# A change to a kernel

A Trainium2 kernel in Tile. Each change is traced through the code before it is run; then its result is given, and at the end why.

## The inputs

From the reference program:

~~~python
D_MODEL = 1024
BATCH = 1
SEQ = 512
DEPTH = 1
HEAD_DIM = 64
GROUP_WIDTH = D_MODEL // 4
MIX_WIDTH = 4 * GROUP_WIDTH
N_GROUP_HEADS = GROUP_WIDTH // HEAD_DIM
SHORT_CONV_K = 3
DSWA_CONFIGS = ((128, 1), (512, 4), (2048, 16))
POOL_WINDOWS = (2, 4, 8, 16)
POOL_GROUP = GROUP_WIDTH // len(POOL_WINDOWS)
ROPE_THETA = 500000.0
ROPE_DIM = HEAD_DIM // 4
Q_BLOCK = 128
MEM_LEN = 256
XA_HEADS = 4
XA_HEAD_DIM = D_MODEL // XA_HEADS
D_FF = ((8 * D_MODEL // 3 + 127) // 128) * 128
FFN_CONV_K = 3
RMS_EPS = 1e-6
NEG_INF = -1e30
FORGET_BIAS_INIT = 3.0
N_IN = 3 * GROUP_WIDTH + 3 * GROUP_WIDTH + 3 * GROUP_WIDTH + N_GROUP_HEADS + GROUP_WIDTH
kernel_name = "hybrid_parallel_heads_conv_dilated_fox_pool"
_drawn_inputs = setup_inputs
def setup_inputs(seed: int = 0) -> dict:
    key = jax.random.key(seed)
    ks = jax.random.split(key, 24)
    f32 = jnp.float32
    nrm = lambda k, shape, s: jax.random.normal(k, shape, f32) * s
    L, D, G = DEPTH, D_MODEL, GROUP_WIDTH
    x = jax.random.normal(ks[0], (BATCH, SEQ, D), f32)
    mem = jax.random.normal(ks[1], (BATCH, MEM_LEN, D), f32)
    offset = jax.random.randint(ks[2], (BATCH, 1), 0, 1024, dtype=jnp.int32)
    positions = (jnp.arange(SEQ, dtype=jnp.int32)[None, :] + offset).astype(jnp.int32)
    return {
        "x": x,
        "mem": mem,
        "positions": positions,
        "g_mix": 1.0 + nrm(ks[3], (L, D), 0.02),
        "w_in": nrm(ks[4], (L, D, N_IN), D ** -0.5),
        "b_forget": FORGET_BIAS_INIT + nrm(ks[5], (L, N_GROUP_HEADS), 0.1),
        "w_sconv": nrm(ks[6], (L, SHORT_CONV_K, G), SHORT_CONV_K ** -0.5),
        "w_pool": nrm(ks[7], (L, len(POOL_WINDOWS), POOL_GROUP, POOL_GROUP), POOL_GROUP ** -0.5),
        "pool_scale": 1.0 + nrm(ks[8], (L, G), 0.02),
        "w_out": nrm(ks[9], (L, MIX_WIDTH, D), MIX_WIDTH ** -0.5),
        "g_xa": 1.0 + nrm(ks[10], (L, D), 0.02),
        "g_mem": 1.0 + nrm(ks[11], (L, D), 0.02),
        "w_xq": nrm(ks[12], (L, D, D), D ** -0.5),
        "w_xkv": nrm(ks[13], (L, D, 2 * D), D ** -0.5),
        "w_xo": nrm(ks[14], (L, D, D), D ** -0.5),
        "g_ffn": 1.0 + nrm(ks[15], (L, D), 0.02),
        "w_up": nrm(ks[16], (L, D, 2 * D_FF), D ** -0.5),
        "w_ffconv": nrm(ks[17], (L, FFN_CONV_K, 2 * D_FF), FFN_CONV_K ** -0.5),
        "w_down": nrm(ks[18], (L, D_FF, D), D_FF ** -0.5),
        "g_final": 1.0 + nrm(ks[19], (D,), 0.02),
    }
def setup_inputs(seed=0):
    import zlib
    import numpy as np
    out = dict(_drawn_inputs(seed))
    spreads = {}
    factors = {'g_mix': 3.281,
     'b_forget': 64.0,
     'pool_scale': 7.327,
     'g_xa': 8.0,
     'g_mem': 8.0,
     'g_ffn': 16.771,
     'g_final': 8.083}
    for name, (base, spread) in spreads.items():
        noise = np.random.default_rng([zlib.crc32(name.encode()), seed]).standard_normal(out[name].shape)
        drawn = base * np.exp(spread * noise) if base else spread * noise
        out[name] = __import__('jax').numpy.asarray(drawn.astype(out[name].dtype))
    for name, factor in factors.items():
        out[name] = (out[name] * factor).astype(out[name].dtype)
    return out
~~~

## The kernel

This version passes the check below. Parts that the changes do not touch are left out, as marked.

~~~python
import math
from contextlib import ExitStack
import numpy as np
import concourse.bass as bass
import concourse.tile as tile
from concourse import mybir
from concourse._compat import with_exitstack
from concourse.masks import make_identity
F32 = mybir.dt.float32
F32R = mybir.dt.float32r
I32 = mybir.dt.int32
AF = mybir.ActivationFunctionType
ALU = mybir.AluOpType
AX = mybir.AxisListType
P = 128
S = 512
D = 1024
KC = D // P
NB = S // P
G = 256
M = 256
DFF = 2816
NJ = DFF // P
HD = 64
EPS = 1e-6
NEG = -1e30
ROPE_DIM = 16
ROPE_THETA = 500000.0
SWA = ((128, 1), (512, 4), (2048, 16))
WINDOWS = (2, 4, 8, 16)
TWO_PI_PARTS = (6.28125, float(np.float32(0.00193500518798828125)), float(np.float32(2 * math.pi - 6.28125 - 0.00193500518798828125)))
ROUND = 12582912.0
# ... lines 33 to 41 stand in the diff
        count += (delta >= 0) & (delta <= window) & (delta % dil == 0)
    c[:, 1 : 1 + S] = np.where(count > 0, np.log(np.maximum(count, 1).astype(np.float64)), NEG).astype(np.float32)
    for t in range(2):
        for half in range(2):
            w = WINDOWS[2 * t + half]
            rows = slice(half * HD, (half + 1) * HD)
            c[rows, 1 + S + t] = 1.0 / w
            c[rows, 3 + S + 16 * t : 3 + S + 16 * t + 16] = 1.0 / np.minimum(np.arange(16) + 1, w)
    return c
@with_exitstack
def trunk(ctx: ExitStack, tc: tile.TileContext, x, mem, positions, g_mix, w_in, b_forget, w_sconv, w_pool,
          pool_scale, w_out, g_xa, g_mem, w_xq, w_xkv, w_xo, g_ffn, w_up, w_ffconv, w_down, g_final, cst, out):
# ... lines 54 to 60 stand in the diff
    dp = ctx.enter_context(tc.tile_pool(name="dp", bufs=1, space=bass.MemoryType.DRAM))
    BANKS = {"gm": 4, "sc": 2, "tr": 1, "po": 1}
    def ps(name, tag="gm"):
        return pp.tile([P, 512], F32, tag=tag, name=name, bufs=BANKS[tag])
    def act4(name, dtype=F32, shape=(2, 512)):
        return ap.tile([P, *shape], dtype, tag="act", name=name)
    def tmp(name, dtype=F32):
        return tp.tile([P, 512], dtype, tag="tmp", name=name)
    def small(name, w):
        return sp.tile([P, w], F32, tag=f"s{w}", name=name)
    def flat(t):
# ... lines 72 to 96 stand in the diff
                l = act4(f"{name}_lo{i}", F32R, (per, width))
                self.hi += [h[:, j, :] for j in range(per)]
                self.lo += [l[:, j, :] for j in range(per)]
        def fill(self, c, src, scale=None):
            if scale is None:
                nc.scalar.copy(self.hi[c], src)
                nc.vector.tensor_tensor(self.lo[c], src, f(self.hi[c]), op=ALU.subtract)
            else:
# ... lines 105 to 113 stand in the diff
                return False
        return True
    def chain(gens):
        for g in gens:
            yield from g
    def pair_gemm(src, parts, name, done, width=512, ks=None, tag="gm"):
        p_ = [ps(f"p_{name}{j}", tag) for j in range(2)]
        ks = ks or list(range(KC))
        for half in range(2):
            part = ks[4 * half : 4 * half + 4]
            k0 = min(part)
            hi, lo = load_split(src[k0 * P : (k0 + 4) * P], f"{name}_{half}")
            for n, k in enumerate(part):
                for j in range(2):
                    cs = slice(j * P, (j + 1) * P)
                    mm3(p_[j][:, :width], hi[:, k - k0, cs], lo[:, k - k0, cs], parts.hi[k], parts.lo[k], k == ks[0], k == ks[-1])
                if n % 2:
# ... lines 131 to 148 stand in the diff
            done(b, p_[b])
    rows0 = cp.tile([8, P], F32, name="rows0")
    nc.scalar.dma_start(rows0, g_mix.rearrange("l (c p) -> (l c) p", p=P))
    ident = cp.tile([P, P], F32, name="ident")
    make_identity(nc, ident)
    ones = cp.tile([P, P], F32, name="ones")
# ... lines 155 to 165 stand in the diff
        nc.gpsimd.dma_start(rows1[8 * i : 8 * i + 8, :], v.rearrange("l (c p) -> (l c) p", p=P))
    nc.gpsimd.dma_start(rows1[24:30, :], w_sconv.rearrange("l k (c p) -> (l k c) p", p=P))
    nc.gpsimd.dma_start(rows1[30:32, :], pool_scale.rearrange("l (c p) -> (l c) p", p=P))
    cc = cp.tile([P, 1 + S + 2 + 32], F32, name="cc")
    nc.gpsimd.dma_start(cc, cst)
    freq = cc[:, 0:1]
# ... lines 172 to 179 stand in the diff
    nc.gpsimd.memset(tri, 1.0)
    nc.gpsimd.affine_select(out=tri, in_=tri, compare_op=ALU.is_ge, fill=0.0, base=0, pattern=[[1, P]], channel_multiplier=-1)
    wpl = cp.tile([P, 2, P], F32, name="wpl")
    nc.gpsimd.memset(wpl, 0.0)
# ... lines 184 to 191 stand in the diff
        s = small(f"s_{name}", n)
        nc.scalar.activation(s, v, AF.Sqrt)
        r = small(f"r_{name}", n)
        nc.vector.reciprocal(r, s)
        t = small(f"t_{name}", n)
        nc.vector.tensor_tensor(t, r, r, op=ALU.mult)
        nc.vector.tensor_tensor(t, t, v, op=ALU.mult)
        nc.vector.tensor_scalar(t, t, -0.5, 1.5, op0=ALU.mult, op1=ALU.add)
        r2 = cp.tile([P, n], F32, name=f"r_{name}")
        nc.vector.tensor_tensor(r2, r, t, op=ALU.mult)
        return r2
    def row_broadcast(r, name, tag):
        pb = ps(f"pb_{name}", tag)
        for b in range(NB):
            dg = tmp(f"dg_{name}{b}")[:, :P]
            nc.vector.tensor_scalar(dg, ident, r[:, b : b + 1], None, op0=ALU.mult)
            nc.tensor.matmul(pb[:, b * P : (b + 1) * P], ones, dg, start=True, stop=True)
        rb = cp.tile([P, S], F32, tag="rb", name=f"rb_{name}", bufs=1)
        nc.scalar.copy(rb, pb)
# ... lines 211 to 216 left out
    xT = [xT[c // 2][:, c % 2, :] for c in range(KC)]
    xg = Parts("xg", KC)
    p_hc = [ps(f"p_hc{j}") for j in range(4)]
    ssx = cp.tile([P, 4, 4], F32, name="ssx")
    for c in range(KC):
        pt = ps(f"pt_x{c}", ("sc", "sc", "tr")[c % 3])
        for b in range(NB):
            nc.tensor.transpose(pt[:, b * P : (b + 1) * P], x_cols[c // 2][:, b, (c % 2) * P : (c % 2) * P + P], ident)
        xg.fill(c, pt, gmix[:, c : c + 1])
        nc.vector.tensor_copy(xT[c], pt)
        hi, lo = first_w[c // 2]
        for j in range(4):
            cs = slice(j * P, (j + 1) * P)
            mm3(p_hc[j], hi[:, c % 2, cs], lo[:, c % 2, cs], xg.hi[c], xg.lo[c], c == 0, c == KC - 1)
    for i in range(4):
        for b in range(NB):
            junk = tmp(f"junk_x{i}{b}")
            nc.scalar.activation(junk[:, :256], x_cols[i][:, b, :], AF.Square, accum_out=ssx[:, b, i : i + 1])
    ss = small("ss_x", 4)
# ... lines 236 to 241 stand in the diff
    nc.vector.tensor_copy(vec, pv[:, 0:32])
    vg = {"xa": vec[:, 0:8], "mem": vec[:, 8:16], "ffn": vec[:, 16:24]}
    scw = vec[:, 24:30]
    pscale = vec[:, 30:32]
    y = Parts("y", KC)
    conv = []
    for j in range(2):
        h = tmp(f"ch{j}")
        nc.vector.tensor_tensor(h, p_hc[j], rb_x, op=ALU.mult)
        u = tmp(f"cc{j}")
        nc.vector.tensor_tensor(u, p_hc[2 + j], rb_x, op=ALU.mult)
        nc.gpsimd.tensor_tensor(u, u, h, op=ALU.mult)
        o = tmp(f"co{j}")
        nc.scalar.activation(o, u, AF.Copy, scale=scw[:, 4 + j : 5 + j])
        nc.vector.scalar_tensor_tensor(o[:, 1:], u[:, : S - 1], scw[:, 2 + j : 3 + j], o[:, 1:], op0=ALU.mult, op1=ALU.add)
        nc.vector.scalar_tensor_tensor(o[:, 2:], u[:, : S - 2], scw[:, j : j + 1], o[:, 2:], op0=ALU.mult, op1=ALU.add)
        conv.append(o)
    def gate_done(j, p_):
        t = tmp(f"cb{j}")
# ... lines 261 to 288 stand in the diff
        t = qkv[nm] = act4(f"{nm}T")
        def done(j, p_):
            plain = tmp(f"{nm}{j}")
            nc.vector.scalar_tensor_tensor(plain, p_, scale, rb_x, op0=ALU.mult, op1=ALU.mult)
            sh = tmp(f"{nm}s{j}")
            nc.vector.stream_shuffle(sh, plain, swap)
            nc.vector.tensor_tensor(sh, sh, sin, op=ALU.mult)
            nc.gpsimd.tensor_tensor(t[:, j, :], plain, cos, op=ALU.mult)
            nc.vector.tensor_tensor(t[:, j, :], t[:, j, :], sh, op=ALU.add)
        return pair_gemm(W[:, c0 : c0 + G], xg, nm, done)
    def plain_pair(nm, c0, scale):
        t = qkv[nm] = act4(f"{nm}T")
        def done(j, p_):
            nc.vector.scalar_tensor_tensor(t[:, j, :], p_, scale, rb_x, op0=ALU.mult, op1=ALU.mult)
        return pair_gemm(W[:, c0 : c0 + G], xg, nm, done)
    def value_tokens(nm, c0):
        t = qkv[nm] = act4(nm, shape=(4, 256))
        def done(b, p_):
            nc.scalar.activation(t[:, b, :], p_[:, :G], AF.Copy, scale=r_x[:, b : b + 1])
        return token_gemm(W[:, c0 : c0 + G], xg, NB, nm, done)
    fox = {}
    def fox_values(c0):
        t = qkv["fv"] = act4("fv", shape=(4, 256))
        fg = small("fg", 16)
        def done(b, p_):
            nc.scalar.activation(t[:, b, :], p_[:, :G], AF.Copy, scale=r_x[:, b : b + 1])
# ... lines 315 to 321 stand in the diff
        nc.scalar.activation(fe, fe, AF.Exp)
        fu = small("fu", 16)
        nc.vector.tensor_scalar(fu, fe, 1.0, None, op0=ALU.add)
        fl = small("fl", 16)
        nc.scalar.activation(fl, fu, AF.Ln)
        fd = small("fd", 16)
        nc.vector.tensor_scalar(fd, fu, -1.0, None, op0=ALU.add)
        nc.vector.tensor_tensor(fd, fe, fd, op=ALU.subtract)
        nc.vector.reciprocal(fu, fu)
        nc.vector.tensor_tensor(fd, fd, fu, op=ALU.mult)
        nc.vector.tensor_tensor(fl, fl, fd, op=ALU.add)
        lf = small("lf", 16)
        nc.vector.scalar_tensor_tensor(lf, fg, 0.0, fl, op0=ALU.min, op1=ALU.subtract)
        before = small("before", 16)
# ... lines 336 to 347 stand in the diff
        nc.vector.tensor_copy(crow[:4], pr[:4, :])
        cd = dp.tile([4, S], F32, name="cd")
        nc.gpsimd.dma_start(cd, crow[:4])
        ck = [act4(f"ck{i}") for i in range(2)]
        fox["ck"] = [ck[h // 2][:, h % 2, :] for h in range(4)]
        for h in range(4):
            nc.gpsimd.dma_start(fox["ck"][h], cd[h : h + 1, :].to_broadcast([P, S]))
    def fox_bias(h, i):
        w = (i + 1) * P
        d = tmp(f"fb{h}{i}")
        nc.gpsimd.tensor_scalar(d[:, :w], fox["ck"][h][:, :w], -1.0, fox["cq"][:, 4 * i + h : 4 * i + h + 1], op0=ALU.mult, op1=ALU.add)
        nc.gpsimd.affine_select(out=d[:, i * P : w], in_=d[:, i * P : w], compare_op=ALU.is_ge, fill=NEG, base=0, pattern=[[-1, P]], channel_multiplier=1)
        return d[:, :w]
    def pool_done(t, p_):
        pn = tmp(f"pn{t}")
        nc.vector.tensor_tensor(pn, p_, rb_x, op=ALU.mult)
        cur = pn
        for lvl in range(2 + 2 * t):
            sh = 1 << lvl
            nxt = tmp(f"pool{t}{lvl}")
            rows = slice(0, P) if lvl < 1 + 2 * t else slice(HD, P)
            if lvl == 1 + 2 * t:
                nc.vector.tensor_copy(nxt[:HD], cur[:HD])
            nc.vector.tensor_copy(nxt[rows, :sh], cur[rows, :sh])
            nc.vector.tensor_tensor(nxt[rows, sh:], cur[rows, sh:], cur[rows, : S - sh], op=ALU.add)
            cur = nxt
        z = tmp(f"z{t}")
        nc.vector.tensor_tensor(z[:, :16], cur[:, :16], invc[:, 16 * t : 16 * t + 16], op=ALU.mult)
        nc.vector.tensor_tensor(z[:, :16], z[:, :16], pn[:, :16], op=ALU.subtract)
        nc.vector.scalar_tensor_tensor(z[:, 16:], cur[:, 16:], invw[:, t : t + 1], pn[:, 16:], op0=ALU.mult, op1=ALU.subtract)
        pool_z.append(z)
    pool_z = []
    def pool_out():
        for t in range(2):
            pz = ps(f"pz{t}")
            nc.tensor.matmul(pz, wpl[:, t, :], pool_z[t], start=True, stop=True)
# ... lines 384 to 409 stand in the diff
        kT = mem_["kT"] = Parts("kT", KC, M)
        for g in range(4):
            yield from pair_gemm(WK[:, g * 256 : g * 256 + 256], mem_["mg"], f"xk{g}", lambda j, p_, g=g: kT.fill(2 * g + j, p_[:, :M]), width=M)
    def mem_values():
        vm_hi = mem_["vh"] = [flat(act4(f"vm_hi{b}", F32R)) for b in range(2)]
        vm_lo = mem_["vl"] = [flat(act4(f"vm_lo{b}", F32R)) for b in range(2)]
# ... lines 416 to 423 stand in the diff
    def attention(name, first, bias_of, rest, share):
        q, k, v = (qkv[name + c] for c in "qkv")
        steps = [(pair, i) for pair in range(2) for i in range(NB)]
        es = {}
        def scores(pair, i):
            w = (i + 1) * P
            for hh in range(2):
                r = slice(hh * HD, hh * HD + HD)
                h = 2 * pair + hh
                psc = ps(f"psc_{name}{h}{i}", "sc")
                nc.tensor.matmul(psc[:, :w], q[r, pair, i * P : w], k[r, pair, :w], start=True, stop=True)
                e = es[h, i] = tmp(f"e_{name}{h}{i}")
                nm = small(f"nm_{name}{h}{i}", 1)
                nc.vector.tensor_tensor_reduce(e[:, :w], psc[:, :w], bias_of(h, i), scale=-1.0, scalar=3.0e38, op0=ALU.add, op1=ALU.min, accum_out=nm)
                den = small(f"den_{name}{h}{i}", 1)
                nc.scalar.activation(e[:, :w], e[:, :w], AF.Exp, bias=nm, scale=-1.0, accum_out=den)
                rd = small(f"rd_{name}{h}{i}", 1)
                nc.vector.reciprocal(rd, den)
                nc.vector.tensor_scalar(e[:, :w], e[:, :w], rd, None, op0=ALU.mult)
        def values(pair, i, po):
            w = (i + 1) * P
            eTs = []
            for hh in range(2):
                h = 2 * pair + hh
                e = es.pop((h, i))
                ptp = ps(f"ptp_{name}{h}{i}", "tr")
                for j in range(i + 1):
                    nc.tensor.transpose(ptp[:, j * P : (j + 1) * P], e[:, j * P : (j + 1) * P], ident)
                eT = tmp(f"eT_{name}{h}{i}")
                nc.scalar.copy(eT[:, :w], ptp[:, :w])
                eTs.append(eT)
            for j in range(i + 1):
                for hh in range(2):
                    h = 2 * pair + hh
                    r = slice(hh * HD, hh * HD + HD)
                    nc.tensor.matmul(po[r, i * P : w], v[:, j, h * HD : h * HD + HD], eTs[hh][:, j * P : (j + 1) * P], start=j == 0, stop=j == i)
        scores(*steps[0])
        po = None
        for n, (pair, i) in enumerate(steps):
            pump(rest, share[0])
            if n + 1 < len(steps):
                scores(*steps[n + 1])
            pump(rest, share[1])
            if i == 0:
                po = ps(f"po_{name}{pair}", "po")
# ... lines 469 to 490 stand in the diff
            self.name, self.h = name, res
            self.hg = Parts(f"{name}g", KC)
            self.acc = acc = tmp(f"acc_{name}")
            self.pairs = []
            for pair in range(4):
                def done(j, p_, pair=pair):
                    c = 2 * pair + j
                    nc.vector.tensor_tensor(res[c], p_, res[c], op=ALU.add)
                    self.hg.fill(c, res[c], g[:, c : c + 1])
                    if c == 0:
                        nc.scalar.activation(acc, res[c], AF.Square)
                    else:
                        sq = tmp(f"sq_{name}{c}")
                        nc.scalar.activation(sq, res[c], AF.Square)
                        nc.gpsimd.tensor_tensor(acc, acc, sq, op=ALU.add)
                self.pairs.append(pair_gemm(Wp[:, pair * 256 : pair * 256 + 256], parts, f"{name}{pair}", done, ks=ks))
        def norm(self):
            pst = ps(f"pst_{self.name}", "po")
            for b in range(NB):
                nc.tensor.matmul(pst[:, b : b + 1], self.acc[:, b * P : (b + 1) * P], ones[:, 0:1], start=True, stop=True)
            return rsqrt_small(pst[:, :4], self.name, 4)
    h1 = Project(w_out[0], y, xT, "h1", vg["xa"], [0, 1, 2, 3, 6, 7, 4, 5])
    for g in h1.pairs:
        pump(g, 99)
    kT, vm_hi, vm_lo = mem_["kT"], mem_["vh"], mem_["vl"]
    yx = Parts("yx", KC)
    qx, ex = {}, {}
    def xq_head(h):
        q = qx[h] = Parts(f"qx{h}", 2)
# ... lines 520 to 526 stand in the diff
                b = 2 * b2 + bb
                t = slice(b * P, (b + 1) * P)
# ... lines 529 to 553 stand in the diff
            cs = slice(c * P, (c + 1) * P)
            p_ = ps(f"p_xo{c}")
            for mc in range(2):
                mm3(p_, vm_hi[mc][:, cs], vm_lo[mc][:, cs], eT.hi[mc], eT.lo[mc], mc == 0, mc == 1)
            yx.fill(c, p_)
    xq_head(0)
    r1 = h1.norm()
    r1s = cp.tile([P, 4], F32, name="r1s")
    nc.vector.tensor_scalar(r1s, r1, 256.0 ** -0.5, None, op0=ALU.mult)
    nr1s = cp.tile([P, 4], F32, name="nr1s")
    nc.vector.tensor_scalar(nr1s, r1s, -1.0, None, op0=ALU.mult)
# ... lines 565 to 570 left out
    xscores(2)
    xvalues(1)
    xscores(3)
    xvalues(2)
    h2 = Project(w_xo[0], yx, h1.h, "h2", vg["ffn"], list(range(KC)))
    pump(h2.pairs[0], 3)
# ... lines 577 to 582 stand in the diff
    fcw = cp.tile([P, 3, 44], F32, name="fcw")
    nc.vector.tensor_copy(fcw.rearrange("p k c -> p (k c)"), pv2[:, 0:132])
    SPLIT_EARLY = 14
    au = {}
    au_hi, au_lo = {}, {}
    def split_tiles(i):
        h, l = act4(f"au_hi{i}", F32R), act4(f"au_lo{i}", F32R)
        for j in range(2):
            au_hi[2 * i + j], au_lo[2 * i + j] = h[:, j, :], l[:, j, :]
    def split_au(c, src):
        nc.scalar.copy(au_hi[c], src)
        nc.vector.tensor_tensor(au_lo[c], src, f(au_hi[c]), op=ALU.subtract)
    ff = {}
    def conv3(p_, t, name):
        u = tmp(f"u_{name}")
        nc.vector.tensor_tensor(u, p_, ff["rb"], op=ALU.mult)
        o = tmp(f"uo_{name}")
        nc.scalar.activation(o, u, AF.Copy, scale=fcw[:, 2, t : t + 1])
        nc.vector.scalar_tensor_tensor(o[:, 1:], u[:, : S - 1], fcw[:, 1, t : t + 1], o[:, 1:], op0=ALU.mult, op1=ALU.add)
        nc.vector.scalar_tensor_tensor(o[:, 2:], u[:, : S - 2], fcw[:, 0, t : t + 1], o[:, 2:], op0=ALU.mult, op1=ALU.add)
        return o
    def a_done(i):
        return lambda j, p_: ff.update({("a", 2 * i + j): conv3(p_, 2 * i + j, f"a{2 * i + j}")})
    def g_done(i):
        def d(j, p_):
            c = 2 * i + j
            o = conv3(p_, NJ + c, f"g{c}")
            sg = tmp(f"sg{c}")
            nc.scalar.activation(sg, o, AF.Silu)
            if c < SPLIT_EARLY:
                if j == 0:
                    split_tiles(i)
                prod = tmp(f"prod{c}")
                nc.gpsimd.tensor_tensor(prod, ff.pop(("a", c)), sg, op=ALU.mult)
                split_au(c, prod)
            else:
                if j == 0:
# ... lines 620 to 625 stand in the diff
        gg = pair_gemm(Wu[:, DFF + i * 256 : DFF + i * 256 + 256], h2.hg, f"upg{i}", g_done(i))
        if i == 0:
            pump(ga, 4)
# ... lines 629 to 644 stand in the diff
            split_au(2 * i + j, au[i][:, j, :])
    gfin = flat(act4("gfin"))
    nc.gpsimd.dma_start(gfin, g_final.rearrange("(o d) -> o d", o=1).to_broadcast([P, D]))
    eps = cp.tile([P, 1], F32, name="eps")
    nc.vector.memset(eps, EPS)
    ss0 = cp.tile([P, 4], F32, name="ss0")
    ss1 = cp.tile([P, 4], F32, name="ss1")
    v0 = cp.tile([P, 4], F32, name="v0")
    for half in range(2):
        cs = slice(half * 512, half * 512 + 512)
        acc = [ps(f"p_dn{half}{b}", ("sc", "sc", "tr", "po")[b] if half == 0 else "gm") for b in range(NB)]
        last = 3 if half else 1
        units = [[i] for i in range(NJ // 2 - last)] + [list(range(NJ // 2 - last, NJ // 2))]
        for unit in units:
            parts = [load_split(w_down[0][i * 256 : i * 256 + 256, cs], f"dn{half}{i}") for i in unit]
            for b in range(NB):
                t = slice(b * P, (b + 1) * P)
                for n, i in enumerate(unit):
                    hi, lo = parts[n]
# ... lines 664 to 668 left out
        for b in range(NB):
            o = h2t[b][:, cs]
            nc.vector.tensor_tensor(o, acc[b], o, op=ALU.add)
            junk = tmp(f"junk_o{b}{half}")
# ... lines 673 to 687 left out
            first = tmp(f"first{b}")
# ... lines 689 to 695 left out
_OUT = (1, S, D)
def kernel(**inputs):
# ... lines 698 to 701 left out
    for name in _INS:
        a = np.ascontiguousarray(inputs[name])
        arrays[f"in_{name}_dram"] = a
        args.append(nc.dram_tensor(f"in_{name}_dram", a.shape, mybir.dt.from_np(a.dtype), kind="ExternalInput").ap())
    c = constants()
    arrays["cst_dram"] = c
    args.append(nc.dram_tensor("cst_dram", c.shape, F32, kind="ExternalInput").ap())
    args.append(nc.dram_tensor("out_dram", _OUT, F32, kind="ExternalOutput").ap())
# ... lines 710 to 713 left out
~~~

## The check

Each version is built for the chip and then run in the instruction-level simulator with its race detector on. The run must end, and the outputs must be finite and agree with the reference within bounds. A version can fail by a data race, a semaphore race, a deadlock, NaN or inf, wrong values, a read of memory that it has not written, or a refusal by the build. The simulator fills memory that was never written with NaN and refuses most reads of bytes that still belong to an earlier tile. Tile gives a tile its slot at its first write; tiles of one tag take their slots in the order in which the code first writes them, while other ready work may be reordered; a deadlock over slots is found when the kernel is built.

## Change 1, to the kernel above

~~~diff
--- before.py
+++ after.py
@@ -33,9 +33,7 @@
 def constants():
     c = np.zeros((P, 1 + S + 2 + 32), np.float32)
     freq = (ROPE_THETA ** (-np.arange(0, ROPE_DIM, 2, dtype=np.float64) / ROPE_DIM)).astype(np.float32)
-    for base in (0, HD):
-        c[base : base + 8, 0] = -freq
-        c[base + 8 : base + 16, 0] = freq
+    c[:, 0] = np.repeat(freq, 16)
     delta = np.arange(P)[:, None] + (S - P) - np.arange(S)[None, :]
     count = np.zeros_like(delta)
     for window, dil in SWA:
@@ -54,7 +52,7 @@
     nc = tc.nc
     cp = ctx.enter_context(tc.tile_pool(name="cp", bufs=1))
     wp = ctx.enter_context(tc.tile_pool(name="wp", bufs=3))
-    ap = ctx.enter_context(tc.tile_pool(name="ap", bufs=30))
+    ap = ctx.enter_context(tc.tile_pool(name="ap", bufs=32))
     tp = ctx.enter_context(tc.tile_pool(name="tp", bufs=12))
     sp = ctx.enter_context(tc.tile_pool(name="sp", bufs=8))
     pp = ctx.enter_context(tc.tile_pool(name="pp", bufs=1, space=bass.MemoryType.PSUM))
@@ -72,25 +70,32 @@
         return t.rearrange("p a b -> p (a b)")
     def f(t):
         return t.bitcast(F32)
-    def load_split(src, name, queue=None):
+    def load_split(src, name, pieces=1):
+        kk, n = src.shape[0] // P, math.prod(src.shape[1:])
         raw = wp.tile([P, 1040], F32, tag="raw", name=f"raw_{name}", bufs=4)
-        if len(src.shape) == 2:
-            kk, n = src.shape[0] // P, src.shape[1]
-            v = raw[:, : kk * n].rearrange("p (k n) -> p k n", n=n)
-            (queue or nc.sync).dma_start(v, src.rearrange("(k p) n -> p k n", p=P))
-        else:
-            kk, n = src.shape[0] // P, src.shape[1] * src.shape[2]
-            v = raw[:, : kk * n].rearrange("p (k n) -> p k n", n=n)
-            for k in range(kk):
-                (queue or nc.sync).dma_start(v[:, k, :].rearrange("p (j n) -> p j n", n=src.shape[2]), src[k * P : (k + 1) * P])
-        hi = wp.tile([P, 1040], F32R, tag="whi", name=f"whi_{name}", bufs=3)[:, : kk * n].rearrange("p (k n) -> p k n", n=n)
-        lo = wp.tile([P, 1040], F32R, tag="wlo", name=f"wlo_{name}", bufs=3)[:, : kk * n].rearrange("p (k n) -> p k n", n=n)
-        nc.scalar.copy(hi, v)
-        nc.vector.tensor_tensor(lo, v, f(hi), op=ALU.subtract)
+        hi = wp.tile([P, 1040], F32R, tag="whi", name=f"whi_{name}", bufs=3)
+        lo = wp.tile([P, 1040], F32R, tag="wlo", name=f"wlo_{name}", bufs=3)
+        raw, hi, lo = (t[:, : kk * n].rearrange("p (k n) -> p k n", n=n) for t in (raw, hi, lo))
+        def piece(i):
+            ks = slice(i * kk // pieces, (i + 1) * kk // pieces)
+            if len(src.shape) == 2:
+                nc.sync.dma_start(raw[:, ks], src[ks.start * P : ks.stop * P].rearrange("(k p) n -> p k n", p=P))
+            else:
+                for k in range(ks.start, ks.stop):
+                    nc.sync.dma_start(raw[:, k, :].rearrange("p (j n) -> p j n", n=src.shape[2]), src[k * P : (k + 1) * P])
+            nc.scalar.copy(hi[:, ks], raw[:, ks])
+            nc.vector.tensor_tensor(lo[:, ks], raw[:, ks], f(hi[:, ks]), op=ALU.subtract)
+        if pieces > 1:
+            return hi, lo, piece
+        piece(0)
         return hi, lo
     class Parts:
-        def __init__(self, name, n, width=512):
+        def __init__(self, name, n, width=512, spare=False):
             self.hi, self.lo = [], []
+            if spare:
+                self.hi = [tmp(f"{name}_hi{i}", F32R) for i in range(n)]
+                self.lo = [tmp(f"{name}_lo{i}", F32R) for i in range(n)]
+                return
             per = 1024 // width
             for i in range((n + per - 1) // per):
                 h = act4(f"{name}_hi{i}", F32R, (per, width))
@@ -105,9 +110,9 @@
                 nc.scalar.activation(self.hi[c], src, AF.Copy, scale=scale)
                 nc.vector.scalar_tensor_tensor(self.lo[c], src, scale, f(self.hi[c]), op0=ALU.mult, op1=ALU.subtract)
     def mm3(psum, ah, al, bh, bl, first, last):
-        nc.tensor.matmul(psum, ah, bh, start=first, stop=False)
-        nc.tensor.matmul(psum, ah, bl, start=False, stop=False)
-        nc.tensor.matmul(psum, al, bh, start=False, stop=last)
+        nc.tensor.matmul(psum, ah, bh, start=first, stop=False, skip_group_check=True)
+        nc.tensor.matmul(psum, ah, bl, start=False, stop=False, skip_group_check=True)
+        nc.tensor.matmul(psum, al, bh, start=False, stop=last, skip_group_check=True)
     def pump(gen, n):
         for _ in range(n):
             if next(gen, "end") == "end":
@@ -131,18 +136,20 @@
                     yield
         for j in range(2):
             done(j, p_[j])
-    def token_gemm(src, parts, blocks, name, done, tag="gm"):
+    def token_gemm(src, parts, blocks, name, done, tags=("gm",) * 4):
         n = src.shape[1]
-        p_ = [ps(f"p_{name}{b}", tag) for b in range(blocks)]
+        per = 512 // n
+        banks = [ps(f"p_{name}{i}", tags[i]) for i in range(blocks // per)]
+        p_ = [banks[b // per][:, b % per * n : b % per * n + n] for b in range(blocks)]
         for half in range(2):
             hi, lo = load_split(src[half * 512 : half * 512 + 512], f"{name}_{half}")
             for k in range(4 * half, 4 * half + 4):
                 for b in range(blocks):
                     t = slice(b * P, (b + 1) * P)
-                    o, kk = p_[b][:, :n], k % 4
-                    nc.tensor.matmul(o, parts.hi[k][:, t], hi[:, kk, :], start=k == 0, stop=False)
-                    nc.tensor.matmul(o, parts.lo[k][:, t], hi[:, kk, :], start=False, stop=False)
-                    nc.tensor.matmul(o, parts.hi[k][:, t], lo[:, kk, :], start=False, stop=k == KC - 1)
+                    kk = k % 4
+                    nc.tensor.matmul(p_[b], parts.hi[k][:, t], hi[:, kk, :], start=k == 0 and b % per == 0, stop=False, skip_group_check=per > 1)
+                    nc.tensor.matmul(p_[b], parts.lo[k][:, t], hi[:, kk, :], start=False, stop=False, skip_group_check=per > 1)
+                    nc.tensor.matmul(p_[b], parts.hi[k][:, t], lo[:, kk, :], start=False, stop=k == KC - 1, skip_group_check=per > 1)
                 if k % 2:
                     yield
         for b in range(blocks):
@@ -155,11 +162,21 @@
     nc.gpsimd.memset(ones, 1.0)
     W = w_in[0]
     W_h_c = W[:, 0 : 4 * G].rearrange("k (j two n) -> k j two n", two=2, n=G)[:, :, 0, :]
-    x_cols, first_w = [], []
-    for i in range(4):
-        t = act4(f"x_cols{i}", shape=(4, 256))
-        nc.sync.dma_start(t, x[0, :, i * 256 : (i + 1) * 256].rearrange("(b p) d -> p b d", p=P))
-        x_cols.append(t)
+    warm = cp.tile([P, 1], F32, name="warm")
+    nc.scalar.copy(warm, ones[:, 0:1])
+    x_cols = [act4(f"x_cols{i}", shape=(4, 256)) for i in range(4)]
+    def load_x(c0, c1):
+        i, o = divmod(c0 * P, 256)
+        src = x[0, :, c0 * P : c1 * P].rearrange("(b p) d -> p b d", p=P)
+        nc.sync.dma_start(x_cols[i][:, :, o : o + (c1 - c0) * P], src)
+    load_x(0, 1)
+    hi, lo, piece = load_split(W_h_c[0 : 2 * P], "hc0", 2)
+    first_w = [(hi, lo)]
+    piece(0)
+    load_x(1, 2)
+    piece(1)
+    for i in range(1, 4):
+        load_x(2 * i, 2 * i + 2)
         first_w.append(load_split(W_h_c[2 * i * P : (2 * i + 2) * P], f"hc{i}"))
     rows1 = cp.tile([32, P], F32, name="rows1")
     for i, v in enumerate((g_xa, g_mem, g_ffn)):
@@ -172,8 +189,9 @@
     dbias = cc[:, 1 : 1 + S]
     invw = cc[:, 1 + S : 3 + S]
     invc = cc[:, 3 + S : 35 + S]
-    pos_i = tmp("pos_i", I32)
-    nc.gpsimd.dma_start(pos_i, positions.to_broadcast([P, S]))
+    pos_i = cp.tile([P, 32], I32, name="pos_i")
+    for i in range(8):
+        nc.gpsimd.dma_start(pos_i[16 * i : 16 * i + 16, :], positions[0].rearrange("(g c) -> g c", c=32))
     bfg = cp.tile([P, 4], F32, name="bfg")
     nc.gpsimd.dma_start(bfg, b_forget.to_broadcast([P, 4]))
     tri = cp.tile([P, P], F32, name="tri")
@@ -184,8 +202,6 @@
     for g in range(4):
         r = slice((g % 2) * HD, (g % 2) * HD + HD)
         nc.gpsimd.dma_start(wpl[r, g // 2, r], w_pool[0, g])
-    rows2 = cp.tile([44, 3, P], F32, name="rows2")
-    nc.gpsimd.dma_start(rows2, w_ffconv[0].rearrange("k (c p) -> c k p", p=P))
     def rsqrt_small(ss, name, n):
         v = small(f"v_{name}", n)
         nc.vector.tensor_scalar(v, ss, 1.0 / D, EPS, op0=ALU.mult, op1=ALU.add)
@@ -236,6 +252,38 @@
     nc.vector.tensor_reduce(ss, ssx, axis=AX.X, op=ALU.add)
     r_x = rsqrt_small(ss, "x", 4)
     rb_x = row_broadcast(r_x, "x", "po")
+    def rope_tables():
+        pos = tmp("pos")[:, :32]
+        nc.vector.tensor_copy(pos, pos_i)
+        ang = tmp("ang")[:, :32]
+        nc.vector.tensor_scalar(ang, pos, freq, None, op0=ALU.mult)
+        for step in (float(2 ** 20), float(2 ** 10), 1.0):
+            k = tmp("rk")[:, :32]
+            nc.vector.tensor_scalar(k, ang, 1.0 / (2 * math.pi * step), ROUND, op0=ALU.mult, op1=ALU.add)
+            nc.vector.tensor_scalar(k, k, -ROUND, None, op0=ALU.add)
+            for part in TWO_PI_PARTS:
+                nc.vector.scalar_tensor_tensor(ang, k, -part * step, ang, op0=ALU.mult, op1=ALU.add)
+        pi = 3.1415925
+        nc.vector.tensor_scalar(ang, ang, pi, -pi, op0=ALU.min, op1=ALU.max)
+        parts = cp.tile([P, 3, 32], F32, name="rope_parts")
+        nc.scalar.activation(parts[:, 1, :], ang, AF.Sin)
+        half = tmp("half")[:, :32]
+        nc.vector.scalar_tensor_tensor(half, ang, -1.0, ang, op0=ALU.mult, op1=ALU.min)
+        nc.vector.tensor_scalar(half, half, math.pi / 2, None, op0=ALU.add)
+        nc.scalar.activation(parts[:, 2, :], half, AF.Sin)
+        nc.vector.tensor_scalar(parts[:, 0, :], parts[:, 1, :], -1.0, None, op0=ALU.mult)
+        rd = dp.tile([3, 8, S], F32, name="rd")
+        nc.gpsimd.dma_start(rd.rearrange("t f (g c) -> (f g) t c", c=32), parts)
+        for base in (0, HD):
+            for i in range(2):
+                rows = slice(base + 8 * i, base + 8 * i + 8)
+                nc.gpsimd.dma_start(sin[rows, :], rd[i])
+                nc.gpsimd.dma_start(cos[rows, :], rd[2])
+    cos = cp.tile([P, S], F32, name="cos")
+    sin = cp.tile([P, S], F32, name="sin")
+    nc.gpsimd.memset(cos, 1.0)
+    nc.gpsimd.memset(sin, 0.0)
+    rope_tables()
     pv = ps("pv", "tr")
     nc.tensor.transpose(pv[:, 0:32], rows1, ident[:32, :32])
     vec = cp.tile([P, 32], F32, name="vec")
@@ -261,28 +309,6 @@
         nc.vector.tensor_tensor(t, p_, rb_x, op=ALU.mult)
         nc.gpsimd.tensor_tensor(t, t, conv[j], op=ALU.mult)
         y.fill(j, t)
-    def rope_tables():
-        pos = tmp("pos")
-        nc.vector.tensor_copy(pos, pos_i)
-        ang = tmp("ang")
-        nc.vector.tensor_scalar(ang, pos, freq, None, op0=ALU.mult)
-        for step in (float(2 ** 20), float(2 ** 10), 1.0):
-            k = tmp("rk")
-            nc.vector.tensor_scalar(k, ang, 1.0 / (2 * math.pi * step), ROUND, op0=ALU.mult, op1=ALU.add)
-            nc.vector.tensor_scalar(k, k, -ROUND, None, op0=ALU.add)
-            for part in TWO_PI_PARTS:
-                nc.vector.scalar_tensor_tensor(ang, k, -part * step, ang, op0=ALU.mult, op1=ALU.add)
-        pi = 3.1415925
-        nc.vector.tensor_scalar(ang, ang, pi, -pi, op0=ALU.min, op1=ALU.max)
-        sin = cp.tile([P, S], F32, name="sin")
-        nc.scalar.activation(sin, ang, AF.Sin)
-        half = tmp("half")
-        nc.vector.scalar_tensor_tensor(half, ang, -1.0, ang, op0=ALU.mult, op1=ALU.min)
-        nc.vector.tensor_scalar(half, half, math.pi / 2, None, op0=ALU.add)
-        cos = cp.tile([P, S], F32, name="cos")
-        nc.scalar.activation(cos, half, AF.Sin)
-        return cos, sin
-    cos, sin = rope_tables()
     swap = [(i + 8) % 16 if i < 16 else i for i in range(32)]
     qkv = {}
     def rope_pair(nm, c0, scale):
@@ -315,7 +341,7 @@
             nc.vector.scalar_tensor_tensor(fg[:, 4 * b : 4 * b + 4], p_[:, G : G + 4], r_x[:, b : b + 1], bfg, op0=ALU.mult, op1=ALU.add)
             if b == NB - 1:
                 fox_sums(fg)
-        return token_gemm(W[:, c0 : c0 + G + 4], xg, NB, "fv", done)
+        return token_gemm(W[:, c0 : c0 + G + 4], xg, NB, "fv", done, ("sc", "sc", "tr", "po"))
     def fox_sums(fg):
         fe = small("fe", 16)
         nc.vector.scalar_tensor_tensor(fe, fg, -1.0, fg, op0=ALU.mult, op1=ALU.min)
@@ -336,12 +362,12 @@
         nc.vector.memset(before[:, 0:4], 0.0)
         for b in range(1, NB):
             nc.vector.tensor_tensor(before[:, 4 * b : 4 * b + 4], before[:, 4 * b - 4 : 4 * b], lf[:, 4 * b - 4 : 4 * b], op=ALU.add)
-        pc = ps("pc")
+        pc = ps("pc", "tr")
         nc.tensor.matmul(pc[:, :16], tri, lf, start=True, stop=False)
         nc.tensor.matmul(pc[:, :16], ones, before, start=False, stop=True)
         cq = fox["cq"] = cp.tile([P, 16], F32, name="cq")
         nc.vector.tensor_copy(cq, pc[:, :16])
-        pr = ps("pr")
+        pr = ps("pr", "tr")
         for b in range(NB):
             nc.tensor.transpose(pr[:4, b * P : (b + 1) * P], cq[:, 4 * b : 4 * b + 4], ident)
         crow = tmp("crow")
@@ -384,26 +410,28 @@
             y.fill(6 + t, pz, pscale[:, t : t + 1])
         yield
     mem_ = {}
-    def mem_parts():
-        ssm = small("ss_m", 2)
-        m_tok = []
+    def mem_norm():
+        ssm = small("ss_m", 4)
+        m_tok = mem_["m"] = [flat(act4(f"m_tok{b}")) for b in range(2)]
         for b in range(2):
-            t = flat(act4(f"m_tok{b}"))
-            nc.gpsimd.dma_start(t, mem[0, b * P : (b + 1) * P, :])
-            m_tok.append(t)
-        for b in range(2):
-            junk = flat(act4(f"junk_m{b}"))
-            nc.scalar.activation(junk, m_tok[b], AF.Square, accum_out=ssm[:, b : b + 1])
-        r_m = rsqrt_small(ssm, "m", 2)
+            nc.gpsimd.dma_start(m_tok[b], mem[0, b * P : (b + 1) * P, :])
+            for i in range(2):
+                junk = tmp(f"junk_m{b}{i}")
+                nc.scalar.activation(junk, m_tok[b][:, 512 * i : 512 * i + 512], AF.Square, accum_out=ssm[:, 2 * i + b : 2 * i + b + 1])
+        ss = small("ss_m2", 2)
+        nc.vector.tensor_tensor(ss, ssm[:, 0:2], ssm[:, 2:4], op=ALU.add)
+        r_m = rsqrt_small(ss, "m", 2)
         for b in range(2):
             nc.scalar.activation(m_tok[b], m_tok[b], AF.Copy, scale=r_m[:, b : b + 1])
+        yield
+    def mem_parts():
         mg = mem_["mg"] = Parts("mg", KC, M)
         for c in range(KC):
             pt = ps(f"pt_m{c}")
             for b in range(2):
-                nc.tensor.transpose(pt[:, b * P : (b + 1) * P], m_tok[b][:, c * P : (c + 1) * P], ident)
+                nc.tensor.transpose(pt[:, b * P : (b + 1) * P], mem_["m"][b][:, c * P : (c + 1) * P], ident)
             mg.fill(c, pt[:, :M], vg["mem"][:, c : c + 1])
-            if c % 4 == 3:
+            if c % 2:
                 yield
     WK = w_xkv[0]
     def mem_keys():
@@ -416,8 +444,8 @@
         def done(g):
             cs = slice(g * 256, g * 256 + 256)
             def d(b, p_):
-                nc.scalar.copy(vm_hi[b][:, cs], p_[:, :256])
-                nc.vector.tensor_tensor(vm_lo[b][:, cs], p_[:, :256], f(vm_hi[b][:, cs]), op=ALU.subtract)
+                nc.scalar.copy(vm_hi[b][:, cs], p_)
+                nc.vector.tensor_tensor(vm_lo[b][:, cs], p_, f(vm_hi[b][:, cs]), op=ALU.subtract)
             return d
         for g in range(4):
             yield from token_gemm(WK[:, D + g * 256 : D + g * 256 + 256], mem_["mg"], 2, f"xv{g}", done(g))
@@ -469,22 +497,21 @@
             values(pair, i, po)
             if i == NB - 1:
                 y.fill(first + pair, po)
-    for g in (rope_pair("dq", 3 * G, HD ** -0.5), rope_pair("dk", 4 * G, 1.0), value_tokens("dv", 5 * G)):
+    for g in (fox_values(8 * G), rope_pair("dq", 3 * G, HD ** -0.5), rope_pair("dk", 4 * G, 1.0), value_tokens("dv", 5 * G)):
         pump(g, 99)
     rest = chain([
-        fox_values(8 * G),
         plain_pair("fq", 6 * G, HD ** -0.5),
         plain_pair("fk", 7 * G, 1.0),
         pair_gemm(W[:, G : 2 * G], xg, "cb", gate_done),
+        mem_norm(),
+        pair_gemm(W[:, 9 * G + 4 : 10 * G + 4], xg, "pl", pool_done),
+        mem_parts(),
+        pool_out(),
+        mem_keys(),
+        mem_values(),
     ])
     attention("d", 2, lambda h, i: dbias[:, S - (i + 1) * P :], rest, (1, 1))
-    pump(rest, 99)
-    def memory():
-        yield from mem_parts()
-        yield from mem_keys()
-        yield from mem_values()
-    rest = chain([pair_gemm(W[:, 9 * G + 4 : 10 * G + 4], xg, "pl", pool_done), mem_parts(), pool_out(), mem_keys(), mem_values()])
-    attention("f", 4, fox_bias, rest, (1, 1))
+    attention("f", 4, fox_bias, rest, (2, 2))
     pump(rest, 99)
     class Project:
         def __init__(self, Wp, parts, res, name, g, ks):
@@ -520,7 +547,7 @@
         pump(pair_gemm(w_xq[0][:, h * 256 : h * 256 + 256], h1.hg, f"xq{h}", q.fill), 99)
     def xscores(h):
         q = qx[h]
-        e = ex[h] = act4(f"ex{h}", shape=(4, 256))
+        e = ex[h] = [tmp(f"ex{h}{b2}").rearrange("p (b m) -> p b m", b=2) for b2 in range(2)]
         for b2 in range(2):
             p_ = ps(f"p_xs{h}{b2}", "sc")
             for bb in range(2):
@@ -529,25 +556,25 @@
                 pw = p_[:, bb * 256 : bb * 256 + 256]
                 for j in range(2):
                     kc = 2 * h + j
-                    mm3(pw, q.hi[j][:, t], q.lo[j][:, t], kT.hi[kc], kT.lo[kc], j == 0, j == 1)
+                    mm3(pw, q.hi[j][:, t], q.lo[j][:, t], kT.hi[kc], kT.lo[kc], j == 0 and bb == 0, j == 1)
             mx = small(f"mx{h}{b2}", 2)
             nc.vector.tensor_reduce(mx, p_.rearrange("p (b m) -> p b m", b=2), axis=AX.X, op=ALU.max)
             nc.vector.tensor_tensor(mx, mx, nr1s[:, 2 * b2 : 2 * b2 + 2], op=ALU.mult)
             den = small(f"denx{h}{b2}", 2)
             for bb in range(2):
                 b = 2 * b2 + bb
-                nc.scalar.activation(e[:, b, :], p_[:, bb * 256 : bb * 256 + 256], AF.Exp, bias=mx[:, bb : bb + 1], scale=r1s[:, b : b + 1], accum_out=den[:, bb : bb + 1])
+                nc.scalar.activation(e[b2][:, bb, :], p_[:, bb * 256 : bb * 256 + 256], AF.Exp, bias=mx[:, bb : bb + 1], scale=r1s[:, b : b + 1], accum_out=den[:, bb : bb + 1])
             nc.vector.reciprocal(den, den)
             for bb in range(2):
                 b = 2 * b2 + bb
-                nc.vector.tensor_scalar(e[:, b, :], e[:, b, :], den[:, bb : bb + 1], None, op0=ALU.mult)
+                nc.vector.tensor_scalar(e[b2][:, bb, :], e[b2][:, bb, :], den[:, bb : bb + 1], None, op0=ALU.mult)
     def xvalues(h):
         e = ex[h]
-        eT = Parts(f"exT{h}", 2)
+        eT = Parts(f"exT{h}", 2, spare=True)
         for mc in range(2):
             pt = ps(f"pt_xe{h}{mc}", ("tr", "po")[mc])
             for b in range(NB):
-                nc.tensor.transpose(pt[:, b * P : (b + 1) * P], e[:, b, mc * P : (mc + 1) * P], ident)
+                nc.tensor.transpose(pt[:, b * P : (b + 1) * P], e[b // 2][:, b % 2, mc * P : (mc + 1) * P], ident)
             eT.fill(mc, pt)
         for j in range(2):
             c = 2 * h + j
@@ -577,6 +604,8 @@
     xvalues(3)
     for g in h2.pairs:
         pump(g, 99)
+    rows2 = tmp("rows2")[:44, : 3 * P].rearrange("c (k p) -> c k p", p=P)
+    nc.gpsimd.dma_start(rows2, w_ffconv[0].rearrange("k (c p) -> c k p", p=P))
     pv2 = ps("pv2", "tr")
     for k in range(3):
         nc.tensor.transpose(pv2[:, 44 * k : 44 * k + 44], rows2[:, k, :], ident[:44, :44])
@@ -620,6 +649,16 @@
                     au[i] = act4(f"au{i}")
                 nc.gpsimd.tensor_tensor(au[i][:, j, :], ff.pop(("a", c)), sg, op=ALU.mult)
         return d
+    h2t = []
+    def h2_tokens(n):
+        if n < 2 * NB:
+            b, half = n // 2, n % 2
+            if half == 0:
+                h2t.append(flat(act4(f"h2t{b}")))
+            pt = ps(f"pt_h{b}{half}", "sc")
+            for c in range(4):
+                nc.tensor.transpose(pt[:, c * P : (c + 1) * P], h2.h[4 * half + c][:, b * P : (b + 1) * P], ident)
+            nc.scalar.copy(h2t[b][:, half * 512 : half * 512 + 512], pt)
     Wu = w_up[0]
     for i in range(NJ // 2):
         ga = pair_gemm(Wu[:, i * 256 : i * 256 + 256], h2.hg, f"upa{i}", a_done(i))
@@ -629,16 +668,12 @@
             r2 = h2.norm()
             pump(gg, 2)
             ff["rb"] = row_broadcast(r2, "h2", "po")
+        pump(ga, 2)
+        h2_tokens(2 * i)
         pump(ga, 99)
+        pump(gg, 2)
+        h2_tokens(2 * i + 1)
         pump(gg, 99)
-        if i == 0:
-            h2t = [flat(act4(f"h2t{b}")) for b in range(NB)]
-            for b in range(NB):
-                for half in range(2):
-                    pt = ps(f"pt_h{b}{half}", "sc")
-                    for c in range(4):
-                        nc.tensor.transpose(pt[:, c * P : (c + 1) * P], h2.h[4 * half + c][:, b * P : (b + 1) * P], ident)
-                    nc.scalar.copy(h2t[b][:, half * 512 : half * 512 + 512], pt)
     for i in range(SPLIT_EARLY // 2, NJ // 2):
         split_tiles(i)
         for j in range(2):
~~~

### Trace

1. Hunks in order.
 - `constants()`: column 0 becomes `np.repeat(freq, 16)`.
 - Pool `ap`: 30 to 32 slots of 4096 bytes.
 - `load_split`: optional `pieces`, no `queue`. `Parts`: `spare` takes tag `tmp`. `mm3`: `skip_group_check`.
 - `token_gemm`: packs `512 // n` blocks per bank, with a tag per bank.
 - Start: `warm`, split `load_x`, `hc0` in two pieces. `pos_i` becomes `[P, 32]`; `rows2` moves to `tmp`.
 - `rope_tables` computes on 32 columns and goes through DRAM tile `rd`.
 - `fox_values` uses sc, sc, tr, po; `pc` and `pr` use `tr`.
 - `mem_norm` is split from `mem_parts`; `rest` is one chain over both attentions.
 - `xscores` and `xvalues`: `ex` and `exT` in `tmp`, one `start` per bank.
 - `h2_tokens` is spread over the FFN loop.

2. Is the rope table indexed correctly? `freq` has 8 entries, so `np.repeat` gives 128. Row p holds freq[p // 16], and `pos_i[16 * i : 16 * i + 16, :]` gives it positions 32(p % 16) onward. Thus p = f*16 + g. The store `"t f (g c) -> (f g) t c"` merges f (step 512) with g (step 32, count 16); 16*32 = 512, so the merge is regular. Row 37 is f = 2, g = 5, landing at columns 160 to 191 of `rd[:, 2]`. Plane 0 is -sin, plane 1 sin, plane 2 cos.

3. Are all rows of `cos` and `sin` defined? The memsets fill 1 and 0, then rows base to base+15 (bases 0 and 64) are loaded: -sin first, sin second, matching the old sign of `freq`. Elsewhere freq was 0, giving sin 0 and cos 1. Both tiles exist before `rope_tables()` is called. The store to `rd` and the loads from it are dependent DMAs; the Trainium skill's DMA page says queues do not order them, but `rd` is a tracked tile, so a completion wait is generated.

4. `load_split`, with `kk` = 2 and `pieces` = 2: piece 0 covers k 0:1, piece 1 covers 1:2; `n` = prod(2, 256) = 512, total 1024 of 1040. With pieces 1, fv has 4*260 = 1040, exactly the tile. Each piece writes raw, hi and lo before `first_w[0]` is read in the loop over c. No printed caller passes `queue`. `load_x(0,1)` and `(1,2)` fill columns 0:128 and 128:256 of `x_cols[0]`; `load_x(2,4)` fills all of tile 1.

5. Does the packed `token_gemm` keep its sums? For dv, n = 256, per = 2, two banks. At k = 0, b = 0 has start True and clears the whole bank's bits; b = 1 has start False on columns 256:512, whose bits are now clear, so it overwrites. From k = 1 all accumulate. The PSUM page names this idiom: start only on the first matmul in the bank, disjoint columns. Could b = 1 be scheduled before b = 0? Both write one bank of one PSUM tile, where two TensorE instructions keep queue order, so code order decides. For fv, 512 // 260 = 1, four banks, each with its own start. For mem values, blocks 2 over one bank.

6. `xscores` does the same: bb = 0, j = 0 starts, then bb = 1, j = 0 overwrites cleared columns. Both write one bank of one PSUM tile, so the order holds. The `skip_group_check` flags cover every such matmul.

7. PSUM tags: fv holds sc, sc, tr, po while `p_hc` or its successors hold gm. `pb_x` in po was copied out, `pv` in tr too. `fox_sums` runs at b = 3 after block 2 (tr) was read, so `pc` gets tr, then `pr` after `cq`. fv is fully pumped before attention uses these tags. In the chain only gm is used, beside attention's sc, tr, po.

8. `act` slots, 32. After the first loop: xT 4, xg 8, fv 1, ck 2, dq, dk, dv 3 = 18 (x_cols are done). Attention d pumps 16: fq 4, fk 4, cb 4, mem_norm 1, pl 3. Adds fq, fk 2, y0 pair 2, m_tok 2, y1 pair 2: 26. Attention f finishes pl, freeing xg; d tiles are freed too. Then xT 4, fv, ck, fq, fk 5, y 8, mg 4, kT 4, vm 4, m_tok 2 = 31 at most. It fits.

9. Later: xT 4, y 8, kT 4, vm 4, h1g 8 = 28. Cross attention now asks fewer `act` tiles, since ex and exT left; lines 565 to 570 are not printed. FFN: xT 4, h2g 8, h2t 4, early splits 14 and au 4 would be 34. But `h2_tokens(2 * i + 1)` reaches 7 at i = 3, when splits number 8: 24 live; xT is then free, and the rest reaches 30. Afterwards h2g is free for the 8 late split tiles. No cycle.

10. `tmp`, 12 slots. Attention holds up to 4 e, 2 eT and a bias; pool_done peaks at z0, pn, two levels, z, about 5 beside 4 e: 9. cb holds 2 conv tiles and a `t` beside 4 e. Cross attention: two heads of ex are 4, exT adds 4. `acc_h1` ends at norm, `rows2` takes one slot after h2. All below 12.

11. Space, in bytes per partition. ap 131,072; tp 24,576; wp 16,640 + 12,480 + 12,480 = 41,600: 197,248. cp: rows0, ident, ones, rows1, tri 2,560; cc 2,208; wpl 1,024; rb, cos, sin 6,144; fcw 544; pos_i 128; rope_parts 384; vec 128; ssx and cq 128; about thirteen tiles of 32, 416: 13,664. sp: s1, s2, s4 at 32 and s16 at 64, times 8: 1,280. Sum 212,192, against about 208 KiB. 800 remain; the old `rows2` of 1,536 would not have fitted. Unprinted small tiles could eat some of it, though nothing printed does.

12. Values and names: `ssm` columns 2*i + b are all written, and 0:2 + 2:4 sums the halves for b = 0, 1. `mem_["m"]` is set in mem_norm, earlier in the chain. `fox["ck"]` and `fox["cq"]` are set before either attention. At i = 0, `pump(ga, 2)` finishes ga after `ff["rb"]` is set, and later pumps on it end at once. `rows2` is 44 by 384 in a 512-wide tile, written by its DMA before the transposes. GpSimd touches no PSUM in the new lines.

13. Weighing: no certain fault was found. Remaining risk is the 800-byte margin and the builder's acceptance of bare `tmp` tiles under `f()`. The riskiest new access is block b = 1 accumulating without its own start; it is closed by `start=k == 0 and b % per == 0` issued first in the same bank. The forecast is that the version passes.

Verdict before the run: it passes the check (chance of passing: 83 in 100).

### Result

The version passed the check.

## Why change 1 passed

A near version was refused by the build:

~~~text
ValueError: Not enough space for pool "sp" with 1.25 kb per partition, max_allocated=0 in MemoryType.SB. There was 0.375 kb per partition left
  Pool allocated at kernel.py:57
  line 746, in kernel: trunk(tc, *args)
~~~

From that version to this one:

~~~diff
--- before.py
+++ after.py
@@ -203,6 +203,4 @@
         r = slice((g % 2) * HD, (g % 2) * HD + HD)
         nc.gpsimd.dma_start(wpl[r, g // 2, r], w_pool[0, g])
-    rows2 = cp.tile([44, 3, P], F32, name="rows2")
-    nc.gpsimd.dma_start(rows2, w_ffconv[0].rearrange("k (c p) -> c k p", p=P))
     def rsqrt_small(ss, name, n):
         v = small(f"v_{name}", n)
@@ -607,4 +605,6 @@
     for g in h2.pairs:
         pump(g, 99)
+    rows2 = tmp("rows2")[:44, : 3 * P].rearrange("c (k p) -> c k p", p=P)
+    nc.gpsimd.dma_start(rows2, w_ffconv[0].rearrange("k (c p) -> c k p", p=P))
     pv2 = ps("pv2", "tr")
     for k in range(3):
~~~

The place most likely to break was SBUF space. The change raises `ap` from `bufs=30` to `bufs=32`, which adds 2 × 4,096 = 8,192 bytes per partition.

The near version kept `rows2 = cp.tile([44, 3, P], F32, name="rows2")`. That tile has only 44 partitions, but the allocator still reserves its bytes on all 128: 3 × 128 × 4 = 1,536 per partition. The build refused it: pool "sp" needs 1.25 kb, and 0.375 kb was left. The shortfall is 0.875 kb, or 896 bytes.

Here `rows2 = tmp("rows2")[:44, : 3 * P]` borrows one of the twelve existing 2,048-byte slots of tag `tmp`. `cp` shrinks by 1,536 bytes, so 1,536 − 896 = 640 remain after `sp`. The deciding rule is the message's: every pool must fit in what the other pools open at the same time leave.

The move adds no slot fault. The DMA fills `rows2` before the transposes with `ident[:44, :44]` read it, and by then `xvalues(3)` and the `h2` pairs are coded.

The packed banks are the second risk. `start=k == 0 and b % per == 0` and `j == 0 and bb == 0` leave one clearing matmul per bank, and later groups use disjoint columns. The PSUM page of the Trainium skill names that idiom. The kernel before the change already had two starts per bank in `xscores`, the second only after the first group had ended, and it passes; a version with two open groups on the same partitions of one bank, each with its own start, is not shown.

On a chip. No chip run of this version is shown, and a pass in the simulator leaves that open.

The trace in hindsight. Step 11 decided it: it sized the old `rows2` at 1,536 bytes and concluded that it "would not have fitted", which the near version's refusal confirms.

Its "800 remain" (step 13: "800-byte margin") is false. The message gives 384 + 1,536 − 1,280 = 640. Step 11's printed items do add up to 212,192.

The remaining slot, bank and index counts recount correctly. The pass settles the doubt about F32R `tmp` tiles under `f()`, and that the slot order has no cycle. Step 9 rested partly on left-out lines. Step 5's issue order rested on both matmuls writing one bank of one PSUM tile; the pass agrees with it, for the simulator only.

To carry over. When a change enlarges one pool, add up every SBUF pool open at the same time in bytes per partition, counting a tile with few partitions at its full free-dimension size, and leave room for tiles that are not printed. A constant used once may fit in a slot that already exists.
